# A change to a kernel

A Trainium2 kernel in Tile for eight cores. Each change is traced through the code before it is run; then its result is given, and at the end why.

## The inputs

From the reference program:

~~~python
D_MODEL = 2048
BATCH = 1
SEQ = 256
DEPTH = 1
GRID_W = 64
CTX_LEN = 256
N_MIXERS = 3
CHUNK = 64
EPS = 1e-6
GATE_CLIP = 30.0
FFN_HIDDEN = -(-8 * D_MODEL // (3 * 256)) * 256
HG_DK = 128
HG_HEADS = D_MODEL // HG_DK
HG_KEY_W = HG_HEADS * HG_DK
HG_DV = D_MODEL // HG_HEADS
HG_VAL_W = HG_HEADS * HG_DV
GLA_HEADS = 4
GLA_KEY_W = D_MODEL // 2
GLA_VAL_W = D_MODEL
GLA_DK = GLA_KEY_W // GLA_HEADS
GLA_DV = GLA_VAL_W // GLA_HEADS
GLA_GATE_RANK = 16
GLA_GATE_NORM = 16.0
DN_DK = 128
DN_DV = 128
DN_QK_HEADS = D_MODEL // 128
DN_V_HEADS = 2 * DN_QK_HEADS
DN_KEY_W = DN_QK_HEADS * DN_DK
DN_VAL_W = DN_V_HEADS * DN_DV
DN_QKV_W = 2 * DN_KEY_W + DN_VAL_W
CONV_K = 5
N_HG = (DEPTH + N_MIXERS - 1) // N_MIXERS
N_GLA = (DEPTH + N_MIXERS - 2) // N_MIXERS
N_DN = DEPTH // N_MIXERS
kernel_name = "hybrid_bidir_hgrn2_gla_deltanet_dit"
~~~

The reference program's inputs, by name, type and shape, before any split over the cores:

~~~text
x: bfloat16 [1, 256, 2048]
c: bfloat16 [1, 2048]
ctx: bfloat16 [1, 256, 2048]
c_ctx: bfloat16 [2048]
w_ada: bfloat16 [1, 2048, 12288]
b_ada: bfloat16 [1, 12288]
norm_mix: bfloat16 [1, 2048]
norm_ffn: bfloat16 [1, 2048]
hg_lb_logits: bfloat16 [1, 2048]
hg_w_in: bfloat16 [1, 2048, 6144]
hg_w_f: bfloat16 [1, 2, 2048, 2048]
hg_o_norm: bfloat16 [1, 128]
hg_w_o: bfloat16 [1, 2048, 2048]
gla_w_in: bfloat16 [0, 2048, 6144]
gla_w_g1: bfloat16 [0, 2, 2048, 16]
gla_w_g2: bfloat16 [0, 2, 16, 1024]
gla_b_g: bfloat16 [0, 2, 1024]
gla_o_norm: bfloat16 [0, 512]
gla_w_o: bfloat16 [0, 2048, 2048]
dn_w_in: bfloat16 [0, 2048, 12288]
dn_conv: bfloat16 [0, 5, 8192]
dn_w_b: bfloat16 [0, 2, 2048, 32]
dn_w_a: bfloat16 [0, 2, 2048, 32]
dn_a_log: bfloat16 [0, 2, 32]
dn_dt_bias: bfloat16 [0, 2, 32]
dn_o_norm: bfloat16 [0, 128]
dn_w_o: bfloat16 [0, 4096, 2048]
ffn_w_gate: bfloat16 [1, 2048, 5632]
ffn_w_up: bfloat16 [1, 2048, 5632]
ffn_w_down: bfloat16 [1, 5632, 2048]
final_norm: bfloat16 [2048]
~~~

## The kernel

This version passes the check below. Parts that the changes do not touch are left out, as marked.

~~~python
import numpy as np
import concourse.bass as bass
from concourse import mybir
from concourse.bass import ds
from contextlib import ExitStack
F32 = mybir.dt.float32
BF16 = mybir.dt.bfloat16
U8 = mybir.dt.uint8
ACT = mybir.ActivationFunctionType
ALU = mybir.AluOpType
ALL = ("core_a", "core_b", "hbm")
EPS = 1e-6
D = 2048
KT = 16
GROUPS = [list(range(8))]
PIECES = (256, 256, 192)
ROWB = 16
ROWF = 28
def input_shard_spec():
    return {
        "hg_w_f": (None, None, None, ALL),
        "hg_w_o": (None, None, ALL),
        "ffn_w_gate": (None, None, ALL),
        "ffn_w_up": (None, None, ALL),
        "ffn_w_down": (None, ALL, None),
    }
def _masks():
    i = np.arange(128)
    s, t = i[:, None], i[None, :]
    m = np.zeros((128, 7, 128), np.uint8)
    for l in range(7):
        m[:, l, :] = ((s >> (l + 1)) == (t >> (l + 1))) & ((s >> l) != (t >> l))
    return m
def kernel(tc, ins, outs):
    nc = tc.nc
    out = outs[0]
    pid = nc.partition_id()
    V, S, G, T, P = nc.vector, nc.scalar, nc.gpsimd, nc.tensor, nc.sync
    E = mybir.EngineType
    def col(g):
        return ds(pid * 256 + g * 2048, 256)
    masks_d = nc.inline_tensor(_masks(), name="lvl_masks")
    ident_d = nc.inline_tensor(np.eye(128, dtype=np.float32), name="ident32")
    def after(dma, op):
        tc.add_manual_dep(dma.ins, op.ins.name, mybir.DependencyInfo(mybir.DependencyClass.Sync, mybir.DependencyReason.DATA), reason="hold the load behind the exchange")
    with ExitStack() as es:
        pool = es.enter_context(tc.sbuf_pool(name="sb", bufs=1))
        ps = es.enter_context(tc.psum_pool(name="ps", bufs=1))
        def at(shape, dt, name, o):
            return pool.tile(shape, dt, name=name, tag=name, offset=o)
        def nbytes(shape, dt):
            n = mybir.dt.size(dt)
            for d in shape[1:]:
                n *= d
            return (n + 31) // 32 * 32
        class Region:
            def __init__(self, start, end):
                self.o, self.end = start, end
            def __call__(self, shape, dt, name):
                o = self.o
                self.o += nbytes(shape, dt)
                assert self.o <= self.end, (name, self.o, self.end)
                return at(shape, dt, name, o)
        def psb(shape, dt, name, tag):
            return ps.tile(shape, dt, name=name, tag=tag, bufs={"big": 4, "tp": 2, "sm": 2}[tag])
        K = 1024
# ... lines 67 to 69 left out
        r3 = r2end
        r4 = r3 + 16 * K
# ... lines 72 to 76 left out
        wq = R1([128, KT, 256], BF16, "wq")
# ... lines 78 to 81 left out
        xr = [R2([128, D], BF16, f"xr{j}") for j in range(4)]
        R3 = Region(r3, r4)
        aTc = [R3([128, 4, 256], BF16, f"aTc{i}") for i in range(4)]
        aTl = [R3([128, 4, 256], BF16, f"aTl{i}") for i in range(4)]
        R4 = Region(r4, r5)
        ada = [R4([128, KT, 256], BF16, f"ada{g}") for g in range(4)]
        junk = [at([128, D], BF16, f"junk{i}", r5 + i * 4 * K) for i in range(2)]
        wo = at([128, KT, 256], BF16, "wo", r6)
        vr1 = new([32, 128], BF16, "vr1")
        vr = new([30, 128], BF16, "vr")
        vc1 = new([128, 32], F32, "vc1")
        vc = new([128, 30], F32, "vc")
        sg2 = new([128, 32], F32, "sg2")
        s2 = new([128, KT, 2], BF16, "s2")
        ident32 = new([128, 128], F32, "ident32s")
        ident = new([128, 128], BF16, "ident")
        ones32 = new([128, 128], F32, "ones32")
# ... lines 99 to 101 left out
        sjunk = new([128, 8], F32, "sjunk")
        scr2 = new([128, 1], F32, "scr2")
        mhalf = new([128, 2], F32, "mhalf")
        rows = new([128, 8], F32, "rows")
# ... lines 106 to 108 left out
        ss = [new([128, 2], F32, f"ss{j}") for j in range(2)]
# ... lines 110 to 112 left out
        fnb = new([128, 256], F32, "fnb")
        fnr = new([128, 256], BF16, "fnr")
        bcol = new([128, 8], F32, "bcol")
        A4 = new([128, 2], F32, "A4")
        dg5 = new([128, 2, 128], BF16, "dg5")
        hb = [new([128, 2, 128], BF16, f"hb{t}") for t in range(2)]
# ... lines 119 to 121 left out
        S.dma_start(out=vr1[0:16, :], in_=ins["c"][0, :].rearrange("(k p) -> k p", p=128))
        S.dma_start(out=vr1[16:32, :], in_=ins["c_ctx"][:].rearrange("(k p) -> k p", p=128))
        S.dma_start(out=ident32[:], in_=ident_d[:, :])
# ... lines 125 to 129 left out
        for g in range(2):
            for i in range(2):
                P.dma_start(out=ada01[g][i][:], in_=wa[:, 8 * i:8 * i + 8, col(g)])
        def load_wf(i):
            return [P.dma_start(out=wf[i][:, d], in_=ins["hg_w_f"][0, d, 512 * i:512 * i + 512, :].rearrange("(k p) c -> p k c", p=128)) for d in range(2)]
        load_wf(0)
        G.memset(scr2[:], 1.0)
        G.memset(mhalf[:], -0.5)
        G.tensor_tensor(scr2[:], scr2[:], mhalf[:, 0:1], ALU.pow)
        G.dma_start(out=vr[0:16, :], in_=ins["norm_mix"][0, :].rearrange("(k p) -> k p", p=128))
        for g in range(6):
            G.dma_start(out=vr[ROWB + 2 * g:ROWB + 2 * g + 2, :], in_=ins["b_ada"][0, col(g)].rearrange("(t p) -> t p", p=128))
        G.dma_start(out=vr[ROWF:ROWF + 2, :], in_=ins["norm_ffn"][0, col(0)].rearrange("(t p) -> t p", p=128))
        V.memset(ones32[:], 1.0)
        V.memset(inv16[:], 1.0 / D)
        V.tensor_copy(ident[:], ident32[:])
        def rsqrt(t):
            G.tensor_tensor(t, t, mhalf[:, 0:t.shape[1]], ALU.pow)
        def sum8(dst, src):
            V.tensor_tensor_reduce(sjunk[:], src, ones32[:, 0:8], 1.0, EPS, ALU.mult, ALU.add, dst)
            rsqrt(dst)
        def columns(dst, src, n):
            p_ = psb([128, n], BF16, "pcol", "tp")
            T.transpose(p_[:], src[:], ident[0:n, 0:n])
            V.tensor_copy(dst[:], p_[:])
        columns(vc1, vr1, 32)
        S.activation(sg2[:], vc1[:], ACT.Sigmoid)
        V.tensor_tensor(s2[:].rearrange("p k w -> p w k"), vc1[:].rearrange("p (w k) -> p w k", w=2), sg2[:].rearrange("p (w k) -> p w k", w=2), ALU.mult)
        def norm(i):
            S.activation(junk[0][:], xr[2 * i][:], ACT.Square, scale=D ** -0.5, accum_out=ss[i][:, 0:1])
            V.tensor_tensor_reduce(junk[1][:], xr[2 * i + 1][:], xr[2 * i + 1][:], 1.0 / D, EPS, ALU.mult, ALU.add, ss[i][:, 1:2])
            V.tensor_scalar(ss[i][:, 0:1], ss[i][:, 0:1], EPS, None, ALU.add)
            rsqrt(ss[i][:])
            for hf in range(2):
                sl = slice(hf * 1024, hf * 1024 + 1024)
                for j in range(2):
                    V.tensor_scalar(xr[2 * i + j][:, sl], xr[2 * i + j][:, sl], ss[i][:, j:j + 1], None, ALU.mult)
        def transposes(i, j0, pt):
            for kk in range(4):
                k = 4 * i + kk
                for j in range(2):
                    T.transpose(pt[:, kk, j * 128:(j + 1) * 128], xr[j0 + j][:, k * 128:(k + 1) * 128], ident[:])
        def ctx_tile(i):
            pt = psb([128, 4, 256], BF16, "pt", "tp" if i < 2 else "big")
            transposes(i, 0, pt)
            if i % 2 == 0:
                V.tensor_copy(aTc[i][:], pt[:])
            else:
                S.copy(aTc[i][:], pt[:])
        norm(0)
        prc = psb([128, 8], F32, "prc", "sm")
        def prow(g):
            for ct in range(2):
                i = g * 2 + ct
                for k in range(KT):
                    T.matmul(prc[:, 2 * i:2 * i + 2], lhsT=ada01[g][k // 8][:, k % 8, ct * 128:(ct + 1) * 128], rhs=s2[:, k, :], start=(k == 0), stop=(k == KT - 1))
        prow(0)
        for i in range(3):
            ctx_tile(i)
        columns(vc, vr, 30)
        prow(1)
        last = V.tensor_tensor(rows[:].rearrange("p (i w) -> p i w", w=2), prc[:].rearrange("p (i w) -> p i w", w=2), vc[:, ROWB:ROWB + 4].unsqueeze(2).to_broadcast([128, 4, 2]), ALU.add)
        with tc.collective(replica_groups=GROUPS, shared_outs=[modall[:]], sems=1) as cc:
            (recv,) = cc.sems
            n = cc.remote_dma_broadcast_einops(modall[:], rows[:], remote_sem=recv, repeat="R p f -> S p R f")
            cc.wait_inc(recv, n, acquire=[modall[:]])
        ctx_tile(3)
        for q in load_wf(1):
            after(q, last)
        load_wf(2)
        for j in range(2):
            P.dma_start(out=xr[2 + j][:], in_=xl[j])
        load_wf(3)
        wi = ins["hg_w_in"][0].rearrange("(k p) c -> p k c", p=128)
        P.dma_start(out=wq[:], in_=wi[:, :, col(0)])
        P.dma_start(out=wvg[:, :, 0:256], in_=wi[:, :, col(1)])
        P.dma_start(out=wvg[:, :, 256:512], in_=wi[:, :, col(2)])
        P.dma_start(out=xown[:], in_=ins["x"][0].rearrange("(j p) d -> p j d", p=128)[:, :, col(0)])
        P.dma_start(out=lvl[:], in_=masks_d[:, :, :])
        P.dma_start(out=onb[:], in_=ins["hg_o_norm"][0:1, :].to_broadcast([128, 128]))
        P.dma_start(out=fnr[:], in_=ins["final_norm"][col(0)].unsqueeze(0).to_broadcast([128, 256]))
        for j in range(3):
            P.dma_start(out=ada[j][:], in_=wa[:, :, col(2 + j)])
        P.dma_start(out=wo[:], in_=ins["hg_w_o"][0].rearrange("(k p) c -> p k c", p=128))
        P.dma_start(out=ada[3][:], in_=wa[:, :, col(5)])
# ... lines 215 to 218 left out
        V.scalar_tensor_tensor(mA, mv[:, :, 1], 1.0, nmv, ALU.add, ALU.mult)
        def modulate(dst, src, k, w, dve):
            a, b = modA[:, k, w:w + 1], modB[:, k, w:w + 1]
            if dve:
                V.tensor_scalar(dst, src, a, b, ALU.mult, ALU.add)
            else:
                S.activation(dst, src, ACT.Identity, bias=b, scale=a)
        B = Region(r2, r2end)
# ... lines 227 to 229 left out
        assert B.o <= r2b
        pz = [psb([128, 512], F32, f"pz{i}", "big") for i in range(4)]
        def zmm(k, hd, lat):
            hh, d = hd // 2, hd % 2
            a = (aTl if lat else aTc)[k // 4][:, k % 4, :]
            T.matmul(pz[hd][:, lat * 256:lat * 256 + 256], lhsT=wf[k // 4][:, d, k % 4, hh * 128:(hh + 1) * 128], rhs=a, start=(k == 0), stop=(k == KT - 1))
        for k in range(KT):
            a = aTc[k // 4][:, k % 4, :]
            modulate(a, a, k, 1, k % 4 != 3)
            for hd in range(4):
                zmm(k, hd, 0)
        V.tensor_copy(fnb[:], fnr[:])
        norm(1)
        def lat_tile(i):
            pt = psb([128, 4, 256], BF16, "pt", "tp")
            transposes(i, 2, pt)
            for kk in range(4):
                modulate(aTl[i][:, kk, :], pt[:, kk, :], 4 * i + kk, 0, kk % 2 == 0)
        def zl(i, hh):
            for k in range(4 * i, 4 * i + 4):
                for d in range(2):
                    zmm(k, hh * 2 + d, 1)
        def gates(hh, lat):
            sl = slice(lat * 256, lat * 256 + 256)
            for d in range(2):
                V.tensor_scalar(f[:, 2 * hh + d, sl], pz[2 * hh + d][:, sl], 30.0, -30.0, ALU.min, ALU.max)
            z = f[:, 2 * hh:2 * hh + 2, sl]
            S.activation(kk_[:, 2 * hh:2 * hh + 2, sl], z, ACT.Sigmoid, scale=-1.0)
            S.activation(z, z, ACT.Sigmoid)
        lat_tile(0)
# ... lines 260 to 269 left out
        B = Region(r2b, r2end)
        qs = B([128, 2, 256], F32, "qs")
        q = B([128, 2, 256], BF16, "q")
        vt = B([128, 4, 256], BF16, "vt")
# ... lines 274 to 278 left out
        X = [B([128, 2, 256], BF16, f"X{h}") for h in range(2)]
        Y = [B([128, 2, 256], BF16, f"Y{h}") for h in range(2)]
# ... lines 281 to 286 left out
        og = [B([128, 2, 128], BF16, f"og{h}") for h in range(2)]
        oT = [B([128, 256], BF16, f"oT{h}") for h in range(2)]
        V.memset(zer[:], 0.0)
        pq = psb([128, 2, 256], F32, "pq", "sm")
        for hh in range(2):
            for k in range(KT):
                T.matmul(pq[:, hh, :], lhsT=wq[:, k, hh * 128:(hh + 1) * 128], rhs=aTl[k // 4][:, k % 4, :], start=(k == 0), stop=(k == KT - 1))
        for hd in range(4):
            if hd % 2 == 0:
                V.memset(gx[:, hd, 255:256], 1.0)
                V.tensor_tensor_scan(gx[:, hd, 0:255][:, ::-1], f[:, hd, 1:256][:, ::-1], zer[:].to_broadcast([128, 255]), 1.0, ALU.mult, ALU.add)
            else:
                V.memset(gx[:, hd, 0:1], 1.0)
                V.tensor_tensor_scan(gx[:, hd, 1:256], f[:, hd, 0:255], zer[:].to_broadcast([128, 255]), 1.0, ALU.mult, ALU.add)
            G.tensor_tensor(kg[:, hd, :], gx[:, hd, :], kk_[:, hd, 0:256], ALU.mult)
        def tot(h, l):
            if l == 0:
                return f[:, 2 * h:2 * h + 2, 256:512]
            return tots[h][l - 1][:]
        def total(h, l):
            tl = tot(h, l - 1).rearrange("p a (b w) -> p a b w", w=2)
            (V if l < 4 else G).tensor_tensor(tot(h, l), tl[:, :, :, 0], tl[:, :, :, 1], ALU.mult)
        S.activation(qs[:], pq[:], ACT.Sigmoid)
        V.scalar_tensor_tensor(q[:], pq[:], 128.0 ** -0.5, qs[:], ALU.mult, ALU.mult)
        def tree_init(h):
            fl, kl = f[:, 2 * h:2 * h + 2, 256:512], kk_[:, 2 * h:2 * h + 2, 256:512]
            S.copy(X[h][:, 1, :], kl[:, 1, :])
            S.copy(Y[h][:, 0, :], kl[:, 0, :])
            V.tensor_tensor(X[h][:, 0, :], q[:, h, :], fl[:, 0, :], ALU.mult)
            V.tensor_tensor(Y[h][:, 1, :], q[:, h, :], fl[:, 1, :], ALU.mult)
            V.tensor_tensor(ks[h][:], kl[:, 0, :], kl[:, 1, :], ALU.add)
            total(h, 1)
        def tree_diag(h):
            pd = psb([128, 2, 128], F32, "pl", "tp")
            for j in range(2):
                sl = slice(j * 128, (j + 1) * 128)
                T.matmul(pd[:, j, :], lhsT=ks[h][:, sl], rhs=q[:, h, sl], start=True, stop=True)
            V.tensor_tensor(Ad[h][:], pd[:], ident[:].unsqueeze(1).to_broadcast([128, 2, 128]), ALU.mult)
        def tree_level(h, l):
            H = 1 << l
            nb = 128 // H
            pl = psb([128, 2, 128], F32, "pl", "tp")
            if l < 7:
                for j in range(2):
                    sl = slice(j * 128, (j + 1) * 128)
                    dst = pl[:, j, :].rearrange("p (b w u) -> p b w u", w=2, u=H)
                    rF = X[h][:, 0, sl].rearrange("p (b w u) -> p b w u", w=2, u=H)
                    rB = Y[h][:, 1, sl].rearrange("p (b w u) -> p b w u", w=2, u=H)
                    T.matmul(dst[:, :, 1, :], lhsT=Y[h][:, 0, sl], rhs=rF[:, :, 1, :], start=True, stop=True)
                    T.matmul(dst[:, :, 0, :], lhsT=X[h][:, 1, sl], rhs=rB[:, :, 0, :], start=True, stop=True)
            else:
                T.matmul(pl[:, 0, :], lhsT=Y[h][:, 0, 0:128], rhs=X[h][:, 0, 128:256], start=True, stop=True)
                T.matmul(pl[:, 1, :], lhsT=X[h][:, 1, 128:256], rhs=Y[h][:, 1, 0:128], start=True, stop=True)
            tl = tot(h, l).rearrange("p a (b w) -> p a b w", w=2)
            xv = X[h][:].rearrange("p a (b w u) -> p a b w u", w=2, u=H)[:, :, :, 1, :]
            yv = Y[h][:].rearrange("p a (b w u) -> p a b w u", w=2, u=H)[:, :, :, 0, :]
            G.tensor_tensor(xv, xv, tl[:, :, :, 0:1].to_broadcast([128, 2, nb, H]), ALU.mult)
            V.tensor_tensor(yv, yv, tl[:, :, :, 1:2].to_broadcast([128, 2, nb, H]), ALU.mult)
            if 0 < l < 7:
                total(h, l + 1)
            if l < 7:
                V.copy_predicated(Ad[h][:], lvl[:, l:l + 1, :].to_broadcast([128, 2, 128]), pl[:])
            else:
                V.tensor_copy(Ao[h][:], pl[:])
        def states_t():
            pk = psb([128, 4, 2, 128], BF16, "pk", "tp")
            for hd in range(4):
                for j in range(2):
                    T.transpose(pk[:, hd, j, :], kg[:, hd, j * 128:(j + 1) * 128], ident[:])
            S.copy(kgT[:], pk[:])
        def states():
            pst = psb([128, 4, 128], F32, "pst", "sm")
            for hd in range(4):
                hh = hd // 2
                for j in range(2):
                    T.matmul(pst[:, hd, :], lhsT=kgT[:, hd, j, :], rhs=vt[:, j, hh * 128:(hh + 1) * 128], start=(j == 0), stop=(j == 1))
            S.copy(st[:], pst[:])
        po = {}
        def o_raw(h):
            e = slice(h * 128, (h + 1) * 128)
            p_ = po[h] = psb([128, 2, 128], F32, f"po{h}", "sm")
            for j in range(2):
                sl = slice(j * 128, (j + 1) * 128)
                T.matmul(p_[:, j, :], lhsT=X[h][:, 0, sl], rhs=st[:, 2 * h, :], start=True, stop=False)
                T.matmul(p_[:, j, :], lhsT=Y[h][:, 1, sl], rhs=st[:, 2 * h + 1, :], start=False, stop=False)
                T.matmul(p_[:, j, :], lhsT=Ad[h][:, j, :], rhs=vt[:, 2 + j, e], start=False, stop=False)
                T.matmul(p_[:, j, :], lhsT=Ao[h][:, 1 - j, :], rhs=vt[:, 3 - j, e], start=False, stop=True)
            for j in range(2):
                S.activation(sqo[:], p_[:, j, :], ACT.Square, scale=128.0 ** -0.5, accum_out=ss4[h][:, j:j + 1])
            V.tensor_scalar(ss4[h][:], ss4[h][:], EPS, None, ALU.add)
            rsqrt(ss4[h][:])
        def o_out(h):
            for j in range(2):
                V.scalar_tensor_tensor(og[h][:, j, :], po[h][:, j, :], ss4[h][:, j:j + 1], gs[:, j, h * 128:(h + 1) * 128], ALU.mult, ALU.mult)
            pot = psb([128, 2, 128], BF16, "pot", "tp")
            for j in range(2):
                T.transpose(pot[:, j, :], og[h][:, j, :], ident[:])
            return S.copy(oT[h][:], pot[:].rearrange("p j t -> p (j t)"))
        tree_init(0)
        stream = []
        def zh1(i):
            zl(i, 1)
        for i in range(4):
            stream.append((1.06, lambda i=i: zl(i, 1)))
        def z_end():
            gates(1, 1)
            tree_init(1)
        stream.append((0, z_end))
        def vmm(p_, a, j, cs, k0, k1):
            for k in range(k0, k1):
                T.matmul(p_, lhsT=a[k // 4][:, k % 4, j * 128:(j + 1) * 128], rhs=wvg[:, k, cs], start=(k == 0), stop=(k == KT - 1))
        def projection(a, jj, cs, tag, done):
            hold = {}
            def piece(k0):
                if k0 == 0:
                    hold["p"] = psb([128, 256], F32, "pv", tag)
                vmm(hold["p"][:], a, jj, cs, k0, k0 + 4)
                if k0 == 12:
                    done(hold["p"])
            for k0 in range(0, KT, 4):
                stream.append((0.53, lambda k0=k0: piece(k0)))
        for j in range(2):
            projection(aTc, j, slice(0, 256), "sm", lambda p_, j=j: S.copy(vt[:, j, :], p_[:]))
        stream.append((0.5, states))
        for j in range(2):
            projection(aTl, j, slice(0, 256), "big", lambda p_, j=j: S.copy(vt[:, 2 + j, :], p_[:]))
        sgg = qs
        def g_done(p_, j):
            S.activation(sgg[:, j, :], p_[:], ACT.Sigmoid)
            V.tensor_tensor(gs[:, j, :], p_[:], sgg[:, j, :], ALU.mult)
            g3 = gs[:, j, :].rearrange("p (h e) -> p h e", h=2)
            V.tensor_tensor(g3, g3, onb[:].unsqueeze(1).to_broadcast([128, 2, 128]), ALU.mult)
        for j in range(2):
            projection(aTl, j, slice(256, 512), "big", lambda p_, j=j: g_done(p_, j))
        stream.insert(len(stream) - 6, (0.5, lambda: head_done(0)))
        stream.append((0.5, lambda: head_done(1)))
        events = [(2.4, 0, lambda: tree_diag(0)), (7.4, 1, lambda: tree_diag(1)), (6.0, 0, states_t)]
        for l in range(8):
            events.append((2.8 + 1.35 * l, 0, lambda l=l: tree_level(0, l)))
            events.append((7.8 + 1.35 * l, 1, lambda l=l: tree_level(1, l)))
        events.sort(key=lambda e: e[0])
        def head_done(h):
            while any(e[1] == h for e in events):
                events.pop(0)[2]()
            o_raw(h)
        t = 0.0
        for dur, fn in stream:
            while events and events[0][0] <= t:
                events.pop(0)[2]()
                t += 0.2
            fn()
            t += dur
        gup = [[at([128, KT, w], BF16, f"gu{i}{u}", r5 + 32 * sum(PIECES[:i]) * 2 + u * 32 * w)[:] for u in range(2)] for i, w in enumerate(PIECES[:2])]
        gu2 = at([128, KT, 2 * PIECES[2]], BF16, "gu2", r5 + 32 * 1024)
        gup.append([gu2[:, :, 0:128], gu2[:, :, 256:384]])
        def load_gu(i):
            c0 = sum(PIECES[:i])
            r = []
            for u, n in enumerate(("ffn_w_gate", "ffn_w_up")):
                src = ins[n][0].rearrange("(k p) c -> p k c", p=128)[:, :, c0:c0 + PIECES[i]]
                if i == 2:
                    if u == 0:
# ... lines 449 to 456 left out
        wd = [at([128, 6, 512], BF16, f"wd{c}", 16576 + c * 6144) for c in range(4)]
        for c in range(4):
            G.memset(wd[c][64:128, 5, :], 0.0)
        def load_wd(c):
            sl = slice(c * 512, c * 512 + 512)
            return [P.dma_start(out=wd[c][:, 0:5, :], in_=ins["ffn_w_down"][0, 0:640, sl].rearrange("(k p) c -> p k c", p=128)),
                    P.dma_start(out=wd[c][0:64, 5, :], in_=ins["ffn_w_down"][0, 640:704, sl])]
        lg = load_gu(0)
        oall = [at([128, 8, 256], BF16, f"oall{h}", r1 + h * 4 * K) for h in range(2)]
        hallf = [at([128, 8, 131], F32, f"hall{t}", r1 + 8 * K + t * 4192) for t in range(2)]
        hall = [hallf[t][:].bitcast(BF16) for t in range(2)]
        B = Region(r2, r2 + 16 * K)
        payf = [B([128, 131], F32, f"pay{t}") for t in range(2)]
        sqh = [B([128, 2, 128], BF16, f"sqh{t}") for t in range(2)]
        pbc = None
        with tc.collective(replica_groups=GROUPS, shared_outs=[oall[0][:], oall[1][:], hallf[0][:], hallf[1][:]], sems=4) as cc:
            sems = list(cc.sems)
            for h in range(2):
                last = o_out(h)
                n = cc.remote_dma_broadcast_einops(oall[h][:], oT[h][:], remote_sem=sems[h], repeat="R p f -> S p R f")
                cc.wait_inc(sems[h], n, acquire=[oall[h][:]])
            after(lg[1], last)
            pbc = psb([128, 8], F32, "pbc", "big")
            def bcmm(p_, g):
                for ct in range(2):
                    i = g * 2 + ct
                    for k in range(KT):
                        T.matmul(p_[:, i:i + 1], lhsT=ada[g][:, k, ct * 128:(ct + 1) * 128], rhs=s2[:, k, 0:1], start=(k == 0), stop=(k == KT - 1))
            for g in range(3):
                bcmm(pbc, g)
            V.tensor_tensor(bcol[:, 0:6], pbc[:, 0:6], vc[:, ROWB + 4:ROWB + 10], ALU.add)
            V.scalar_tensor_tensor(A4[:], bcol[:, 4:6], 1.0, vc[:, ROWF:ROWF + 2], ALU.add, ALU.mult)
            pxt = psb([128, 2, 256], BF16, "pxt", "tp")
            for ct in range(2):
                for j in range(2):
                    T.transpose(pxt[:, ct, j * 128:(j + 1) * 128], xown[:, j, ct * 128:(ct + 1) * 128], ident[:])
            S.copy(xT[:], pxt[:])
            V.memset(payf[0][:], 0.0)
            V.memset(payf[1][:], 0.0)
            pay = [payf[t][:].bitcast(BF16)[:, 0:260].rearrange("p (c x) -> p c x", c=2) for t in range(2)]
            V.tensor_copy(pay[0][:, :, 128:129], bcol[:, 2:4].unsqueeze(2))
            py = [[psb([128, 128], F32, f"py{t}{ct}", "big") for ct in range(2)] for t in range(2)]
            def ymm(t, h):
                for ct in range(2):
                    for r in range(8):
                        T.matmul(py[t][ct][:], lhsT=wo[:, 2 * r + h, ct * 128:(ct + 1) * 128], rhs=oall[h][:, r, t * 128:(t + 1) * 128], start=(h == 0 and r == 0), stop=(h == 1 and r == 7))
# ... lines 503 to 506 left out
            for t in range(2):
# ... lines 508 to 515 left out
                last = V.tensor_copy(payf[t][:, 130:131], pss[:])
                n = cc.remote_dma_broadcast_einops(hallf[t][:], payf[t][:], remote_sem=sems[2 + t], repeat="R p f -> S p R f")
                cc.wait_inc(sems[2 + t], n, acquire=[hallf[t][:]])
        for q_ in load_gu(1):
            after(q_, last)
        load_gu(2)
        for c in range(4):
            load_wd(c)
        pb5 = psb([128, 8], F32, "pb5", "sm")
        bcmm(pb5, 3)
        V.tensor_tensor(bcol[:, 6:8], pb5[:, 6:8], vc[:, ROWB + 10:ROWB + 12], ALU.add)
        for ct in range(2):
            V.tensor_scalar(dg5[:, ct, :], ident32[:], bcol[:, 6 + ct:7 + ct], None, ALU.mult)
        sst = [B([128, 1], F32, f"sst{t}") for t in range(2)]
        dg = B([128, 2, 128], F32, "dg")
        R = B([128, 2, 128], F32, "R")
        def scale_row(t):
            sum8(sst[t][:], hallf[t][:, :, 130])
            V.tensor_scalar(dg[:, t, :], ident32[:], sst[t][:], None, ALU.mult)
        def scale_row2(t):
            pR = psb([128, 128], F32, "pR", "sm")
            T.matmul(pR[:], lhsT=ones32[:], rhs=dg[:, t, :], start=True, stop=True)
            S.copy(R[:, t, :], pR[:])
        F = Region(r2b, r2end)
        act = F([128, 6, 256], BF16, "act")
        gr = [F([128, 2, 128], F32, f"gr{i}") for i in range(2)]
        ur = [F([128, 2, 128], F32, f"ur{i}") for i in range(2)]
        sg = [F([128, 2, 128], F32, f"sg{i}") for i in range(2)]
        bb = [F([128, 2], F32, f"bb{i}") for i in range(2)]
        part = [F([128, 8, 256], BF16, f"part{t}") for t in range(2)]
        pgu = {}
        V.memset(act[64:128, 5, :], 0.0)
        def gumm(m, u, t):
            if t == 0:
                pgu[m, u] = psb([128, 2, 130], F32, f"pgu{u}", "big")
            n = 129 if t == 0 else 128
            for k in range(KT):
                o_ = (k % 2) * 130
                w = gu2[:, k, 128:256] if m == 5 else gup[m // 2][u][:, k, (m % 2) * 128:(m % 2) * 128 + 128]
                T.matmul(pgu[m, u][:, t, 0:n], lhsT=w, rhs=hall[t][:, k // 2, o_:o_ + n], start=(k == 0), stop=(k == KT - 1))
        def gupost(m, ts=(0, 1)):
            M = 128 if m < 5 else 64
            b = m % 2
            g_, u_ = (pgu[m, 0][0:M], pgu[m, 1][0:M]) if m < 5 else (pgu[m, 0][0:64], pgu[m, 0][64:128])
            t0, t1 = ts[0], ts[-1] + 1
            if t0 == 0:
                V.tensor_copy(bb[b][0:M, 0:1], g_[:, 0, 128:129])
                V.tensor_copy(bb[b][0:M, 1:2], u_[:, 0, 128:129])
            g__, u__, s__ = gr[b][0:M, t0:t1], ur[b][0:M, t0:t1], sg[b][0:M, t0:t1]
            V.tensor_tensor(g__, g_[:, t0:t1, 0:128], R[0:M, t0:t1], ALU.mult)
            S.activation(s__, g__, ACT.Sigmoid, bias=bb[b][0:M, 0:1])
            V.tensor_tensor(u__, u_[:, t0:t1, 0:128], R[0:M, t0:t1], ALU.mult)
            V.scalar_tensor_tensor(g__, g__, bb[b][0:M, 0:1], s__, ALU.add, ALU.mult)
            V.scalar_tensor_tensor(act[0:M, m, t0 * 128:t1 * 128].rearrange("p (t x) -> p t x", x=128), u__, bb[b][0:M, 1:2], g__, ALU.add, ALU.mult)
# ... lines 570 to 582 left out
        for m in (2, 3, 5, 4):
            for u in range(1 if m == 5 else 2):
                gumm(m, u, 0)
                gumm(m, u, 1)
            if m == 4:
                gupost(m, (0,))
                gupost(m, (1,))
            else:
                gupost(m)
        got = [at([128, 8, 256], BF16, f"got{t}", r3 + t * 4 * K) for t in range(2)]
        fallf = [at([128, 8, 130], F32, f"fall{t}", r3 + 8 * K + t * 12 * K) for t in range(2)]
        fall = [fallf[t][:].bitcast(BF16) for t in range(2)]
        res = [at([128, 8, 256], BF16, f"res{t}", r4 + (12 + 4 * t) * K) for t in range(2)]
        finf = [F([128, 130], F32, f"fin{t}") for t in range(2)]
        sf = [F([128, 1], F32, f"sf{t}") for t in range(2)]
        junk2 = F([128, 256], BF16, "junk2")
        V.memset(finf[0][:], 0.0)
        V.memset(finf[1][:], 0.0)
        MS = (0, 1, 2, 3, 5, 4)
        def dmm(p_, t, c, i, m):
            T.matmul(p_, lhsT=wd[c][:, m, i * 128:(i + 1) * 128], rhs=act[:, m, t * 128:(t + 1) * 128], start=(m == MS[0]), stop=(m == MS[-1]))
        def down(t, c):
            pdn = psb([128, 4, 128], F32, "pdn", "big")
            for i in range(4):
                for m in MS:
                    dmm(pdn[:, i, :], t, c, i, m)
            o_ = part[t][:, 2 * c:2 * c + 2, :].rearrange("p s (i x) -> p (s i) x", i=2)
            if c == 3:
                S.copy(o_[:, 0:2], pdn[:, 0:2])
                V.tensor_copy(o_[:, 2:4], pdn[:, 2:4])
            else:
                (S.copy if c % 2 == 0 else V.tensor_copy)(o_, pdn[:])
        def down_first(t, c):
            pd = [psb([128, 128], F32, "pdn", "big") for i in range(4)]
            for i in range(4):
                for m in MS[:-1]:
                    dmm(pd[i][:], t, c, i, m)
            for i in range(4):
                dmm(pd[i][:], t, c, i, MS[-1])
                (S.copy if i % 2 == 0 else V.tensor_copy)(part[t][:, 2 * c + i // 2, (i % 2) * 128:(i % 2) * 128 + 128], pd[i][:])
        with tc.collective(replica_groups=GROUPS, shared_outs=[got[0][:], fallf[0][:], got[1][:], fallf[1][:]], sems=4) as cc:
            sems = list(cc.sems)
            def reduce_send(t):
                n = cc.remote_dma_broadcast_einops(got[t][:], part[t][:], remote_sem=sems[t], rearrange="R p S f -> S p R f")
                cc.wait_inc(sems[t], n, acquire=[got[t][:]])
            def reduce_sum(t):
                pr = psb([128, 2, 128], F32, "pr", "sm")
                for ct in range(2):
                    T.matmul(pr[:, ct, :], lhsT=hb[t][:, ct, :], rhs=ident[:], start=True, stop=False)
                    for r in range(8):
                        T.matmul(pr[:, ct, :], lhsT=got[t][:, r, ct * 128:(ct + 1) * 128], rhs=dg5[:, ct, :], start=False, stop=(r == 7))
                p_ = pr[:].rearrange("p c x -> p (c x)")
                S.activation(junk2[:], p_, ACT.Square, scale=D ** -0.5, accum_out=finf[t][:, 128:129])
                V.tensor_tensor(finf[t][:].bitcast(BF16)[:, 0:256], p_, fnb[:], ALU.mult)
            def gather(t):
                n = cc.remote_dma_broadcast_einops(fallf[t][:], finf[t][:], remote_sem=sems[2 + t], repeat="R p f -> S p R f")
                cc.wait_inc(sems[2 + t], n, acquire=[fallf[t][:]])
            def final(t):
                sum8(sf[t][:], fallf[t][:, :, 128])
                for hf in range(2):
                    sl = slice(4 * hf, 4 * hf + 4)
                    V.tensor_scalar(res[t][:, sl], fall[t][:, sl, 0:256], sf[t][:], None, ALU.mult)
                    (P if hf == 0 else S).dma_start(out=out[0, t * 128:(t + 1) * 128, hf * 1024:hf * 1024 + 1024], in_=res[t][:, sl].rearrange("p r c -> p (r c)"))
            down_first(0, 0)
            for c in range(1, 4):
                down(0, c)
            reduce_send(0)
            for c in range(2):
                down(1, c)
            reduce_sum(0)
            gather(0)
            for c in range(2, 4):
                down(1, c)
            reduce_send(1)
            final(0)
            reduce_sum(1)
            gather(1)
            final(1)
~~~

## The check

Each version is built for the chip and then run in the instruction-level simulator with its race detector on. The run must end, and the outputs must be finite and agree with the reference within bounds. A version can fail by a data race, a semaphore race, a deadlock, NaN or inf, wrong values, a read of memory that it has not written, or a refusal by the build. The simulator fills memory that was never written with NaN and refuses most reads of bytes that still belong to an earlier tile. Tile gives a tile its slot at its first write; tiles of one tag take their slots in the order in which the code first writes them, while other ready work may be reordered; a deadlock over slots is found when the kernel is built. The race detector takes semaphore waits and drains, with what follows from them, as order. Queue order serves between TensorE's matmuls and transposes, except in the row-tile case below; on another engine it does not order a compute instruction's write after an earlier compute instruction's read, whatever the distance. It also counts as data races, when nothing orders them, two engines on one PSUM bank and 32-partition quadrant, reads included; two matmuls from different row tiles of one tiling mode into one bank and quadrant; and two Pool instructions in which different Q7 cores both read or both write the same 16 partitions, the cores being counted from each operand's start partition. A wait on an engine's compute instruction covers its earlier compute instructions. Most reads of SBUF or PSUM bytes last written under another tensor's name are refused, padding included.

## Change 1, to the kernel above

~~~diff
--- before.py
+++ after.py
@@ -137,29 +137,31 @@
         G.memset(mhalf[:], -0.5)
         G.tensor_tensor(scr2[:], scr2[:], mhalf[:, 0:1], ALU.pow)
         G.dma_start(out=vr[0:16, :], in_=ins["norm_mix"][0, :].rearrange("(k p) -> k p", p=128))
-        for g in range(6):
-            G.dma_start(out=vr[ROWB + 2 * g:ROWB + 2 * g + 2, :], in_=ins["b_ada"][0, col(g)].rearrange("(t p) -> t p", p=128))
+        G.dma_start(out=vr[ROWB:ROWB + 12, :].rearrange("(g t) p -> g t p", t=2), in_=ins["b_ada"][0].rearrange("(g r) -> g r", g=6)[:, ds(pid * 256, 256)].rearrange("g (t p) -> g t p", p=128))
         G.dma_start(out=vr[ROWF:ROWF + 2, :], in_=ins["norm_ffn"][0, col(0)].rearrange("(t p) -> t p", p=128))
         V.memset(ones32[:], 1.0)
         V.memset(inv16[:], 1.0 / D)
-        V.tensor_copy(ident[:], ident32[:])
         def rsqrt(t):
-            G.tensor_tensor(t, t, mhalf[:, 0:t.shape[1]], ALU.pow)
+            G.tensor_tensor(t, t, mhalf[0:t.shape[0], 0:t.shape[1]], ALU.pow)
         def sum8(dst, src):
-            V.tensor_tensor_reduce(sjunk[:], src, ones32[:, 0:8], 1.0, EPS, ALU.mult, ALU.add, dst)
+            n = dst.shape[0]
+            V.tensor_tensor_reduce(sjunk[0:n], src, ones32[0:n, 0:8], 1.0, EPS, ALU.mult, ALU.add, dst)
             rsqrt(dst)
         def columns(dst, src, n):
             p_ = psb([128, n], BF16, "pcol", "tp")
             T.transpose(p_[:], src[:], ident[0:n, 0:n])
             V.tensor_copy(dst[:], p_[:])
-        columns(vc1, vr1, 32)
-        S.activation(sg2[:], vc1[:], ACT.Sigmoid)
-        V.tensor_tensor(s2[:].rearrange("p k w -> p w k"), vc1[:].rearrange("p (w k) -> p w k", w=2), sg2[:].rearrange("p (w k) -> p w k", w=2), ALU.mult)
         def norm(i):
-            S.activation(junk[0][:], xr[2 * i][:], ACT.Square, scale=D ** -0.5, accum_out=ss[i][:, 0:1])
-            V.tensor_tensor_reduce(junk[1][:], xr[2 * i + 1][:], xr[2 * i + 1][:], 1.0 / D, EPS, ALU.mult, ALU.add, ss[i][:, 1:2])
-            V.tensor_scalar(ss[i][:, 0:1], ss[i][:, 0:1], EPS, None, ALU.add)
+            V.tensor_tensor_reduce(junk[1][:], xr[2 * i][:], xr[2 * i][:], 1.0 / D, EPS, ALU.mult, ALU.add, ss[i][:, 0:1])
+            S.activation(junk[0][:], xr[2 * i + 1][:], ACT.Square, scale=D ** -0.5, accum_out=ss[i][:, 1:2])
+            if i == 0:
+                V.tensor_copy(ident[:], ident32[:])
+                columns(vc1, vr1, 32)
+                S.activation(sg2[:], vc1[:], ACT.Sigmoid)
+            V.tensor_scalar(ss[i][:, 1:2], ss[i][:, 1:2], EPS, None, ALU.add)
             rsqrt(ss[i][:])
+            if i == 0:
+                V.tensor_tensor(s2[:].rearrange("p k w -> p w k"), vc1[:].rearrange("p (w k) -> p w k", w=2), sg2[:].rearrange("p (w k) -> p w k", w=2), ALU.mult)
             for hf in range(2):
                 sl = slice(hf * 1024, hf * 1024 + 1024)
                 for j in range(2):
@@ -184,7 +186,7 @@
                 for k in range(KT):
                     T.matmul(prc[:, 2 * i:2 * i + 2], lhsT=ada01[g][k // 8][:, k % 8, ct * 128:(ct + 1) * 128], rhs=s2[:, k, :], start=(k == 0), stop=(k == KT - 1))
         prow(0)
-        for i in range(3):
+        for i in range(4):
             ctx_tile(i)
         columns(vc, vr, 30)
         prow(1)
@@ -193,7 +195,6 @@
             (recv,) = cc.sems
             n = cc.remote_dma_broadcast_einops(modall[:], rows[:], remote_sem=recv, repeat="R p f -> S p R f")
             cc.wait_inc(recv, n, acquire=[modall[:]])
-        ctx_tile(3)
         for q in load_wf(1):
             after(q, last)
         load_wf(2)
@@ -238,13 +239,16 @@
             modulate(a, a, k, 1, k % 4 != 3)
             for hd in range(4):
                 zmm(k, hd, 0)
-        V.tensor_copy(fnb[:], fnr[:])
         norm(1)
         def lat_tile(i):
-            pt = psb([128, 4, 256], BF16, "pt", "tp")
-            transposes(i, 2, pt)
-            for kk in range(4):
-                modulate(aTl[i][:, kk, :], pt[:, kk, :], 4 * i + kk, 0, kk % 2 == 0)
+            for hf, tag in enumerate(("tp", "sm")):
+                pt = psb([128, 2, 256], BF16, "ptl", tag)
+                for kk in range(2):
+                    k = 4 * i + 2 * hf + kk
+                    for j in range(2):
+                        T.transpose(pt[:, kk, j * 128:(j + 1) * 128], xr[2 + j][:, k * 128:(k + 1) * 128], ident[:])
+                for kk in range(2):
+                    modulate(aTl[i][:, 2 * hf + kk, :], pt[:, kk, :], 4 * i + 2 * hf + kk, 0, hf == 0)
         def zl(i, hh):
             for k in range(4 * i, 4 * i + 4):
                 for d in range(2):
@@ -287,11 +291,7 @@
         og = [B([128, 2, 128], BF16, f"og{h}") for h in range(2)]
         oT = [B([128, 256], BF16, f"oT{h}") for h in range(2)]
         V.memset(zer[:], 0.0)
-        pq = psb([128, 2, 256], F32, "pq", "sm")
-        for hh in range(2):
-            for k in range(KT):
-                T.matmul(pq[:, hh, :], lhsT=wq[:, k, hh * 128:(hh + 1) * 128], rhs=aTl[k // 4][:, k % 4, :], start=(k == 0), stop=(k == KT - 1))
-        for hd in range(4):
+        def decay(hd):
             if hd % 2 == 0:
                 V.memset(gx[:, hd, 255:256], 1.0)
                 V.tensor_tensor_scan(gx[:, hd, 0:255][:, ::-1], f[:, hd, 1:256][:, ::-1], zer[:].to_broadcast([128, 255]), 1.0, ALU.mult, ALU.add)
@@ -306,8 +306,16 @@
         def total(h, l):
             tl = tot(h, l - 1).rearrange("p a (b w) -> p a b w", w=2)
             (V if l < 4 else G).tensor_tensor(tot(h, l), tl[:, :, :, 0], tl[:, :, :, 1], ALU.mult)
-        S.activation(qs[:], pq[:], ACT.Sigmoid)
-        V.scalar_tensor_tensor(q[:], pq[:], 128.0 ** -0.5, qs[:], ALU.mult, ALU.mult)
+        pq = {}
+        def qmm(hh, k0, k1):
+            if k0 == 0:
+                pq[hh] = psb([128, 256], F32, "pq", "sm")
+            for k in range(k0, k1):
+                T.matmul(pq[hh][:], lhsT=wq[:, k, hh * 128:(hh + 1) * 128], rhs=aTl[k // 4][:, k % 4, :], start=(k == 0), stop=(k == KT - 1))
+            if k1 == KT:
+                S.activation(qs[:, hh, :], pq[hh][:], ACT.Sigmoid)
+                V.scalar_tensor_tensor(q[:, hh, :], pq[hh][:], 128.0 ** -0.5, qs[:, hh, :], ALU.mult, ALU.mult)
+        qmm(0, 0, KT)
         def tree_init(h):
             fl, kl = f[:, 2 * h:2 * h + 2, 256:512], kk_[:, 2 * h:2 * h + 2, 256:512]
             S.copy(X[h][:, 1, :], kl[:, 1, :])
@@ -383,15 +391,9 @@
                 T.transpose(pot[:, j, :], og[h][:, j, :], ident[:])
             return S.copy(oT[h][:], pot[:].rearrange("p j t -> p (j t)"))
         tree_init(0)
-        stream = []
-        def zh1(i):
-            zl(i, 1)
-        for i in range(4):
-            stream.append((1.06, lambda i=i: zl(i, 1)))
-        def z_end():
-            gates(1, 1)
-            tree_init(1)
-        stream.append((0, z_end))
+        stream = [(0.53, lambda k=k: qmm(1, k, k + 4)) for k in range(0, KT, 4)]
+        stream += [(1.06, lambda i=i: zl(i, 1)) for i in range(4)]
+        stream.append((0, lambda: gates(1, 1)))
         def vmm(p_, a, j, cs, k0, k1):
             for k in range(k0, k1):
                 T.matmul(p_, lhsT=a[k // 4][:, k % 4, j * 128:(j + 1) * 128], rhs=wvg[:, k, cs], start=(k == 0), stop=(k == KT - 1))
@@ -405,11 +407,21 @@
                     done(hold["p"])
             for k0 in range(0, KT, 4):
                 stream.append((0.53, lambda k0=k0: piece(k0)))
+        def v_head(h):
+            hold = {}
+            e = slice(h * 128, (h + 1) * 128)
+            def piece(j, k0):
+                if j == 0 and k0 == 0:
+                    hold["p"] = psb([128, 2, 128], F32, "pvh", "big")
+                vmm(hold["p"][:, j, :], aTl, j, e, k0, k0 + 8)
+                if j == 1 and k0 == 8:
+                    S.copy(vt[:, 2:4, e], hold["p"][:])
+            for j in range(2):
+                for k0 in (0, 8):
+                    stream.append((0.53, lambda j=j, k0=k0: piece(j, k0)))
         for j in range(2):
             projection(aTc, j, slice(0, 256), "sm", lambda p_, j=j: S.copy(vt[:, j, :], p_[:]))
-        stream.append((0.5, states))
-        for j in range(2):
-            projection(aTl, j, slice(0, 256), "big", lambda p_, j=j: S.copy(vt[:, 2 + j, :], p_[:]))
+        stream.append((0.5, lambda: states()))
         sgg = qs
         def g_done(p_, j):
             S.activation(sgg[:, j, :], p_[:], ACT.Sigmoid)
@@ -418,24 +430,30 @@
             V.tensor_tensor(g3, g3, onb[:].unsqueeze(1).to_broadcast([128, 2, 128]), ALU.mult)
         for j in range(2):
             projection(aTl, j, slice(256, 512), "big", lambda p_, j=j: g_done(p_, j))
-        stream.insert(len(stream) - 6, (0.5, lambda: head_done(0)))
-        stream.append((0.5, lambda: head_done(1)))
-        events = [(2.4, 0, lambda: tree_diag(0)), (7.4, 1, lambda: tree_diag(1)), (6.0, 0, states_t)]
+        v_head(0)
+        events = [(1.5, 0, lambda: tree_diag(0)), (8.2, 1, lambda: tree_init(1)), (9.0, 1, lambda: tree_diag(1)), (7.6, 0, states_t)]
         for l in range(8):
-            events.append((2.8 + 1.35 * l, 0, lambda l=l: tree_level(0, l)))
-            events.append((7.8 + 1.35 * l, 1, lambda l=l: tree_level(1, l)))
+            events.append((1.9 + 1.35 * l, 0, lambda l=l: tree_level(0, l)))
+            events.append((9.5 + 1.35 * l, 1, lambda l=l: tree_level(1, l)))
+        for hd in range(4):
+            events.append((1.0 + 1.35 * hd, 0, lambda hd=hd: decay(hd)))
         events.sort(key=lambda e: e[0])
         def head_done(h):
             while any(e[1] == h for e in events):
                 events.pop(0)[2]()
             o_raw(h)
-        t = 0.0
-        for dur, fn in stream:
-            while events and events[0][0] <= t:
-                events.pop(0)[2]()
-                t += 0.2
-            fn()
-            t += dur
+        clock = [0.0]
+        def run():
+            for dur, fn in stream:
+                while events and events[0][0] <= clock[0]:
+                    events.pop(0)[2]()
+                    clock[0] += 0.2
+                fn()
+                clock[0] += dur
+            stream.clear()
+        run()
+        head_done(0)
+        v_head(1)
         gup = [[at([128, KT, w], BF16, f"gu{i}{u}", r5 + 32 * sum(PIECES[:i]) * 2 + u * 32 * w)[:] for u in range(2)] for i, w in enumerate(PIECES[:2])]
         gu2 = at([128, KT, 2 * PIECES[2]], BF16, "gu2", r5 + 32 * 1024)
         gup.append([gu2[:, :, 0:128], gu2[:, :, 256:384]])
@@ -471,19 +489,24 @@
         pbc = None
         with tc.collective(replica_groups=GROUPS, shared_outs=[oall[0][:], oall[1][:], hallf[0][:], hallf[1][:]], sems=4) as cc:
             sems = list(cc.sems)
-            for h in range(2):
+            def send_o(h):
                 last = o_out(h)
                 n = cc.remote_dma_broadcast_einops(oall[h][:], oT[h][:], remote_sem=sems[h], repeat="R p f -> S p R f")
                 cc.wait_inc(sems[h], n, acquire=[oall[h][:]])
-            after(lg[1], last)
+                after(lg[2 + h], last)
+            run()
+            head_done(1)
+            send_o(0)
             pbc = psb([128, 8], F32, "pbc", "big")
             def bcmm(p_, g):
                 for ct in range(2):
                     i = g * 2 + ct
                     for k in range(KT):
                         T.matmul(p_[:, i:i + 1], lhsT=ada[g][:, k, ct * 128:(ct + 1) * 128], rhs=s2[:, k, 0:1], start=(k == 0), stop=(k == KT - 1))
-            for g in range(3):
-                bcmm(pbc, g)
+            bcmm(pbc, 0)
+            bcmm(pbc, 1)
+            send_o(1)
+            bcmm(pbc, 2)
             V.tensor_tensor(bcol[:, 0:6], pbc[:, 0:6], vc[:, ROWB + 4:ROWB + 10], ALU.add)
             V.scalar_tensor_tensor(A4[:], bcol[:, 4:6], 1.0, vc[:, ROWF:ROWF + 2], ALU.add, ALU.mult)
             pxt = psb([128, 2, 256], BF16, "pxt", "tp")
@@ -542,9 +565,9 @@
         ur = [F([128, 2, 128], F32, f"ur{i}") for i in range(2)]
         sg = [F([128, 2, 128], F32, f"sg{i}") for i in range(2)]
         bb = [F([128, 2], F32, f"bb{i}") for i in range(2)]
-        part = [F([128, 8, 256], BF16, f"part{t}") for t in range(2)]
         pgu = {}
         V.memset(act[64:128, 5, :], 0.0)
+        V.tensor_copy(fnb[:], fnr[:])
         def gumm(m, u, t):
             if t == 0:
                 pgu[m, u] = psb([128, 2, 130], F32, f"pgu{u}", "big")
@@ -589,72 +612,76 @@
                 gupost(m, (1,))
             else:
                 gupost(m)
-        got = [at([128, 8, 256], BF16, f"got{t}", r3 + t * 4 * K) for t in range(2)]
-        fallf = [at([128, 8, 130], F32, f"fall{t}", r3 + 8 * K + t * 12 * K) for t in range(2)]
-        fall = [fallf[t][:].bitcast(BF16) for t in range(2)]
-        res = [at([128, 8, 256], BF16, f"res{t}", r4 + (12 + 4 * t) * K) for t in range(2)]
-        finf = [F([128, 130], F32, f"fin{t}") for t in range(2)]
-        sf = [F([128, 1], F32, f"sf{t}") for t in range(2)]
+        TP = ((0, 128), (128, 64), (192, 64))
+        got = [at([128, 8, 2 * n], BF16, f"got{i}", r3 + o * K) for i, ((_, n), o) in enumerate(zip(TP, (0, 4, 6)))]
+        fallf = [at([n, 8, 130], F32, f"fall{i}", o) for i, ((_, n), o) in enumerate(zip(TP, (r3 + 8 * K, r4, r4 + 5 * K)))]
+        fall = [t_[:].bitcast(BF16) for t_ in fallf]
+        res = [at([n, 8, 256], BF16, f"res{i}", r4 + (10 + 4 * i) * K) for i, (_, n) in enumerate(TP)]
+        finf = [F([n, 130], F32, f"fin{i}") for i, (_, n) in enumerate(TP)]
+        sf = [F([n, 1], F32, f"sf{i}") for i, (_, n) in enumerate(TP)]
+        part = [F([128, 8, 2, n], BF16, f"part{i}") for i, (_, n) in enumerate(TP)]
         junk2 = F([128, 256], BF16, "junk2")
-        V.memset(finf[0][:], 0.0)
-        V.memset(finf[1][:], 0.0)
+        for t_ in finf:
+            V.memset(t_[:], 0.0)
         MS = (0, 1, 2, 3, 5, 4)
         def dmm(p_, t, c, i, m):
-            T.matmul(p_, lhsT=wd[c][:, m, i * 128:(i + 1) * 128], rhs=act[:, m, t * 128:(t + 1) * 128], start=(m == MS[0]), stop=(m == MS[-1]))
+            o, n = TP[t]
+            T.matmul(p_, lhsT=wd[c][:, m, i * 128:(i + 1) * 128], rhs=act[:, m, o:o + n], start=(m == MS[0]), stop=(m == MS[-1]))
         def down(t, c):
-            pdn = psb([128, 4, 128], F32, "pdn", "big")
+            n = TP[t][1]
+            pdn = psb([128, 4, n], F32, "pdn", "big")
             for i in range(4):
                 for m in MS:
                     dmm(pdn[:, i, :], t, c, i, m)
-            o_ = part[t][:, 2 * c:2 * c + 2, :].rearrange("p s (i x) -> p (s i) x", i=2)
-            if c == 3:
-                S.copy(o_[:, 0:2], pdn[:, 0:2])
-                V.tensor_copy(o_[:, 2:4], pdn[:, 2:4])
-            else:
-                (S.copy if c % 2 == 0 else V.tensor_copy)(o_, pdn[:])
+            o_ = part[t][:, 2 * c:2 * c + 2].rearrange("p s i x -> p (s i) x")
+            (S.copy if c % 2 == 0 else V.tensor_copy)(o_, pdn[:])
         def down_first(t, c):
-            pd = [psb([128, 128], F32, "pdn", "big") for i in range(4)]
+            n = TP[t][1]
+            pd = [psb([128, n], F32, "pdn", tag) for tag in ("sm", "tp", "sm", "tp")]
             for i in range(4):
                 for m in MS[:-1]:
                     dmm(pd[i][:], t, c, i, m)
             for i in range(4):
                 dmm(pd[i][:], t, c, i, MS[-1])
-                (S.copy if i % 2 == 0 else V.tensor_copy)(part[t][:, 2 * c + i // 2, (i % 2) * 128:(i % 2) * 128 + 128], pd[i][:])
-        with tc.collective(replica_groups=GROUPS, shared_outs=[got[0][:], fallf[0][:], got[1][:], fallf[1][:]], sems=4) as cc:
+                (S.copy if i % 2 == 0 else V.tensor_copy)(part[t][:, 2 * c + i // 2, i % 2, :], pd[i][:])
+        with tc.collective(replica_groups=GROUPS, shared_outs=[t_[:] for t_ in got + fallf], sems=6) as cc:
             sems = list(cc.sems)
             def reduce_send(t):
-                n = cc.remote_dma_broadcast_einops(got[t][:], part[t][:], remote_sem=sems[t], rearrange="R p S f -> S p R f")
+                n = cc.remote_dma_broadcast_einops(got[t][:], part[t][:].rearrange("p s i x -> p s (i x)"), remote_sem=sems[t], rearrange="R p S f -> S p R f")
                 cc.wait_inc(sems[t], n, acquire=[got[t][:]])
             def reduce_sum(t):
-                pr = psb([128, 2, 128], F32, "pr", "sm")
+                o, n = TP[t]
+                pr = psb([n, 2, 128], F32, "pr", "sm")
                 for ct in range(2):
-                    T.matmul(pr[:, ct, :], lhsT=hb[t][:, ct, :], rhs=ident[:], start=True, stop=False)
+                    T.matmul(pr[:, ct, :], lhsT=hb[o // 128][:, ct, o % 128:o % 128 + n], rhs=ident[:], start=True, stop=False)
                     for r in range(8):
-                        T.matmul(pr[:, ct, :], lhsT=got[t][:, r, ct * 128:(ct + 1) * 128], rhs=dg5[:, ct, :], start=False, stop=(r == 7))
+                        T.matmul(pr[:, ct, :], lhsT=got[t][:, r, ct * n:(ct + 1) * n], rhs=dg5[:, ct, :], start=False, stop=(r == 7))
                 p_ = pr[:].rearrange("p c x -> p (c x)")
-                S.activation(junk2[:], p_, ACT.Square, scale=D ** -0.5, accum_out=finf[t][:, 128:129])
-                V.tensor_tensor(finf[t][:].bitcast(BF16)[:, 0:256], p_, fnb[:], ALU.mult)
-            def gather(t):
-                n = cc.remote_dma_broadcast_einops(fallf[t][:], finf[t][:], remote_sem=sems[2 + t], repeat="R p f -> S p R f")
-                cc.wait_inc(sems[2 + t], n, acquire=[fallf[t][:]])
+                S.activation(junk2[0:n], p_, ACT.Square, scale=D ** -0.5, accum_out=finf[t][:, 128:129])
+                V.tensor_tensor(finf[t][:].bitcast(BF16)[:, 0:256], p_, fnb[0:n], ALU.mult)
+                n_ = cc.remote_dma_broadcast_einops(fallf[t][:], finf[t][:], remote_sem=sems[3 + t], repeat="R p f -> S p R f")
+                cc.wait_inc(sems[3 + t], n_, acquire=[fallf[t][:]])
             def final(t):
+                o, n = TP[t]
                 sum8(sf[t][:], fallf[t][:, :, 128])
                 for hf in range(2):
                     sl = slice(4 * hf, 4 * hf + 4)
                     V.tensor_scalar(res[t][:, sl], fall[t][:, sl, 0:256], sf[t][:], None, ALU.mult)
-                    (P if hf == 0 else S).dma_start(out=out[0, t * 128:(t + 1) * 128, hf * 1024:hf * 1024 + 1024], in_=res[t][:, sl].rearrange("p r c -> p (r c)"))
+                    (P if hf == 0 else S).dma_start(out=out[0, o:o + n, hf * 1024:hf * 1024 + 1024], in_=res[t][:, sl].rearrange("p r c -> p (r c)"))
             down_first(0, 0)
             for c in range(1, 4):
                 down(0, c)
             reduce_send(0)
-            for c in range(2):
-                down(1, c)
-            reduce_sum(0)
-            gather(0)
-            for c in range(2, 4):
+            for c in range(4):
                 down(1, c)
             reduce_send(1)
+            down(2, 0)
+            reduce_sum(0)
+            for c in range(1, 4):
+                down(2, c)
+            reduce_send(2)
+            reduce_sum(1)
             final(0)
-            reduce_sum(1)
-            gather(1)
+            reduce_sum(2)
             final(1)
+            final(2)
~~~

### Trace

1. The hunks, in order.
   - Set-up: six `b_ada` loads into `vr` become one Pool DMA. `rsqrt` and `sum8` take the operand's partition count. `ident`, `vc1`, `sg2` and `s2` move into `norm(0)`, and the ScalarE/VectorE halves of `norm` swap.
   - `ctx_tile(3)` moves before the exchange of `rows`.
   - `fnb` is copied later. `lat_tile` uses two half banks, tags "tp" and "sm".
   - `decay(hd)` replaces the unrolled scans. `pq` becomes one "sm" tile per head, through `qmm`.
   - Stream: `qmm(1)`, then `zl`, then `gates(1, 1)`. `tree_init(1)` becomes an event at 8.2, and the event times change.
   - `v_head` (tag "big"), `run()`, `head_done` and the order of sends change. `after(lg[2 + h], last)` is new.
   - Tail: three token pieces `TP`, with new `got`, `fallf`, `res`, `part`, and six semaphores.

2. The `b_ada` load: the destination is `vr[ROWB:ROWB + 12, :].rearrange("(g t) p -> g t p", t=2)`. Dim 0 steps two partitions, and dim 1 (t) steps one partition. The Trainium skill, on DMA engines, says an SBUF-side pattern whose non-leading dim steps whole partitions builds, but applies that step inside the row of dim 0. On the chip, rows 17, 19, ..., 27 would then not be filled, and `columns(vc, vr, 30)` reads all 30 rows. Whether the builder first merges g and t into one dim of 12 is not shown. This stays a possible fault.

3. `norm(0)`: `V.tensor_copy(ident[:], ident32[:])` precedes `columns(vc1, vr1, 32)` in the code, and `ctx_tile` follows `norm(0)`. `s2` is written before `prow(0)`. `ss[i][:, 1:2]` comes from ScalarE's accumulator and gets EPS on VectorE; column 0 gets EPS as the reduce's seed. Both columns are written before `rsqrt(ss[i][:])`. Tile supplies the semaphores for these tracked tiles. Closed.

4. `lat_tile`: each half tile is 2 x 256 x 2 = 1024 bytes, within one bank. `hf == 0` gives the first bank to VectorE and the second to ScalarE, so each bank has one reader. Closed.

5. `decay(hd)` reads `f[:, hd, 0:256]` and `kk_[:, hd, 0:256]`, the context half. The version before read the same four slices ahead of the stream, so their writers precede it (`gates` calls among the lines left out). The latent half of heads 2 and 3 is a different matter: it depends on `gates(1, 1)`, which is only in the stream, behind `zl(i, 1)`.

6. Question: does `tree_init(1)` now come after `gates(1, 1)`? Before, `z_end` called the two in sequence. Now one is a stream item of duration 0 and the other an event at 8.2. `run()` pops every event with time at or below `clock[0]` before each item, adding 0.2 per event.
   - `qmm(1, 0, 4)`: 0.53. `qmm(1, 4, 8)`: 1.06.
   - decay 0 (1.0): 1.26. `qmm(1, 8, 12)`: 1.79.
   - diag 0 (1.5): 1.99. Level 0 (1.9): 2.19. `qmm(1, 12, 16)`: 2.72.
   - decay 1 (2.35): 2.92. `zl(0, 1)`: 3.98.
   - level 1 (3.25): 4.18. decay 2 (3.7): 4.38. `zl(1, 1)`: 5.44.
   - level 2 (4.6): 5.64. decay 3 (5.05): 5.84. `zl(2, 1)`: 6.90.
   - level 3 (5.95): 7.10. `zl(3, 1)`: 8.16.
   - Next item is `gates(1, 1)`, but events come first: level 4 (7.3): 8.36. `states_t` (7.6): 8.56. Then 8.2 <= 8.56 holds, so `tree_init(1)` is popped: 8.76. Level 5 (8.65): 8.96. diag 1 (9.0) stays.
   - Only then does `gates(1, 1)` run.

7. Check of the sum: four times 0.53 is 2.12, four times 1.06 is 4.24, nine events give 1.8; total 8.16. The margin at the pop is 0.36, so rounding does not matter.

8. What `tree_init(1)` reads: `fl, kl = f[:, 2:4, 256:512], kk_[:, 2:4, 256:512]`. Its `S.copy(X[1][:, 1, :], kl[:, 1, :])`, the products with `fl`, the sum `ks[1]` and `total(1, 1)` all read it. The writer is `gates(1, 1)`: `V.tensor_scalar(f[:, 2 * hh + d, sl], pz[...])` and two sigmoids. Could a left-out line write these bytes earlier? The latent sums in `pz[2]` and `pz[3]` are made by `zl(i, 1)`, which the stream alone issues, so the real values cannot exist earlier.

9. Could Tile turn the order round? Its dependencies follow the traced order, so a read traced before the write becomes a write-after-read: `gates(1, 1)` waits for `tree_init(1)`. Nothing lets the read see the later write. The bytes are either never written (NaN) or left by an earlier tile, and a read of either is caught. `q[:, 1, :]` is not at fault, since `qmm(1, 12, 16)` ran by 2.72.

10. Remaining places.
   - `lg[2 + h]` needs at least four entries from `load_gu(0)`; that body is partly left out, so the index is not decidable here.
   - `got` pieces occupy r3 to r3+4K, +2K, +2K; `fallf0` takes 4160 bytes from r3+8K, within the 16K of R3. `fallf1` at r4 and `fallf2` at r4+5K (4160 bytes each) end before `res` at r4+10K, which ends at r4+22K, inside the 32K of `ada` and short of `ada[3]` at r4+24K. Closed.
   - `part` totals 4+2+2 KiB, equal to the earlier 8 KiB.
   - `sems[3 + t]` runs 3 to 5 of six, each used once. Closed.
   - `down_first` takes two "sm" and two "tp" tiles, matching two slots each. Closed.
   - `fnb` is written before `reduce_sum` reads it. Closed.

11. Weighing: the early `tree_init(1)` is certain on every schedule, since the emission order is fixed in Python. The folded `b_ada` pattern and the `lg` index are only possible, and the first would also leave rows unwritten. The expected first failure is a read of latent gate values in `f` and `kk_` before anything has put them there.

Verdict before the run: it reads memory that it has not written, or goes out of bounds (chance of passing: 4 in 100).

### Result

The version read memory that it had not written, or went out of bounds.

~~~text
concourse.bass_interp.WorkerFailure: Worker process crashed during simulation: 1 (exit code 1), 2 (exit code 1), 3 (exit code 1), 4 (exit code 1), 5 (exit code 1), 6 (exit code 1), 7 (exit code 1), 8 (exit code 1)
Worker 1 raised ValueError: vr_137: access pattern [[256, 6], [1, 256]] at element offset 2048, with 2-byte elements, spans bytes [0, 512) of each partition, counted from the tensor's first byte there, but the tensor's bytes there are [0, 256). On trn2 a run past the end does not wrap into the next partition: it lands on whatever is allocated after the tensor in the same one. Keep the access inside the tensor, or allocate one tensor that covers the whole range
(The other workers' errors are in this exception's `raised`, and on stderr.)
~~~

## Trying a fix

Step 2 names the place: `vr_137` is `vr`; `[256, 6]` steps two partitions, `[1, 256]` merges t and p, 512 bytes against a row's 256, from row ROWB (2048 / 128 = 16). Six two-row loads are needed. Step 6's early `tree_init(1)` is mended too.

~~~diff
--- before.py
+++ after.py
@@ -138,5 +138,6 @@
         G.tensor_tensor(scr2[:], scr2[:], mhalf[:, 0:1], ALU.pow)
         G.dma_start(out=vr[0:16, :], in_=ins["norm_mix"][0, :].rearrange("(k p) -> k p", p=128))
-        G.dma_start(out=vr[ROWB:ROWB + 12, :].rearrange("(g t) p -> g t p", t=2), in_=ins["b_ada"][0].rearrange("(g r) -> g r", g=6)[:, ds(pid * 256, 256)].rearrange("g (t p) -> g t p", p=128))
+        for g in range(6):
+            G.dma_start(out=vr[ROWB + 2 * g:ROWB + 2 * g + 2, :], in_=ins["b_ada"][0, col(g)].rearrange("(t p) -> t p", p=128))
         G.dma_start(out=vr[ROWF:ROWF + 2, :], in_=ins["norm_ffn"][0, col(0)].rearrange("(t p) -> t p", p=128))
         V.memset(ones32[:], 1.0)
@@ -394,5 +395,5 @@
         stream = [(0.53, lambda k=k: qmm(1, k, k + 4)) for k in range(0, KT, 4)]
         stream += [(1.06, lambda i=i: zl(i, 1)) for i in range(4)]
-        stream.append((0, lambda: gates(1, 1)))
+        stream.append((0, lambda: (gates(1, 1), tree_init(1))))
         def vmm(p_, a, j, cs, k0, k1):
             for k in range(k0, k1):
@@ -432,5 +433,5 @@
             projection(aTl, j, slice(256, 512), "big", lambda p_, j=j: g_done(p_, j))
         v_head(0)
-        events = [(1.5, 0, lambda: tree_diag(0)), (8.2, 1, lambda: tree_init(1)), (9.0, 1, lambda: tree_diag(1)), (7.6, 0, states_t)]
+        events = [(1.5, 0, lambda: tree_diag(0)), (9.0, 1, lambda: tree_diag(1)), (7.6, 0, states_t)]
         for l in range(8):
             events.append((1.9 + 1.35 * l, 0, lambda l=l: tree_level(0, l)))
~~~

Each load fills two whole rows, and `vr` is covered as in the passing kernel. `gates(1, 1)` now always precedes `tree_init(1)`; the clock before it is 8.56, so level 5 and the diagonal of head 1 stay behind. Left open are the length of `lg`, the space in `F`, and `v_head(1)`, which reads `wvg` inside a collective whose shared outputs may lie on it. Chance of passing: 62 in 100.

The patched version passed the check.

The run confirms the two repairs together, in the simulator and not on a chip; neither was tested alone. The patch cures the overrun. It gives up the single `b_ada` load and the separate time of `tree_init(1)`. "Six two-row loads are needed" is too strong: one six-row load per t, with the rows in t-major order and their uses reindexed, also keeps the partitions in dim 0. The forecast's doubt over `wvg` guessed at left-out lines.

## Why change 1 failed

The Trainium skill's page on DMA decides the case: the partition comes from dim 0 alone, and a later dim is stepped inside that partition's row. A chip would be harmed: the second half of each run lands on whatever follows `vr`, and this load leaves rows 17, 19, ..., 27 unfilled, which `columns(vc, vr, 30)` reads. Before the change, one two-row load per g kept its partitions in dim 0.

The trace in hindsight. Step 2 found the real cause but called it "a possible fault"; the forecast rested on step 6, so the outcome was reached by the wrong cause.

Step 11 is false in its weighing: the `b_ada` pattern is not "only possible", and the "expected first failure" was not the gate values.

Steps 6 and 7 recount correctly, so the early `tree_init(1)` is a second fault by the code, but its own failure was not run. The patched version lacks it: one stream item calls `gates(1, 1)` and then `tree_init(1)`.

Step 10's doubt over `lg[2 + h]` rested on left-out lines; the patched version keeps that index and passes.

To carry over. When several DMA loads into SBUF rows are folded into one, check that only dim 0 of the SBUF-side pattern steps partitions, and that the remaining dims fit within the tensor's bytes in one partition. A destination walked through a DGE shape register is exempt from the first check: its later dims may step partitions.
